# A change to a kernel

A Trainium2 kernel in Tile. Each change is traced through the code before it is run; then its result is given, and at the end why.

## The inputs

From the reference program:

~~~python
D_MODEL = 1024
BATCH = 1
SEQ = 512
DEPTH = 1
ROPE_THETA = 10000.0
NORM_EPS = 1e-6
GN_EPS = 1e-5
RET_HEADS = 4
RET_DK = 64
RET_DV = 128
RET_CHUNK = 128
NSA_HEADS = 8
NSA_KV_HEADS = 2
NSA_DK = 64
NSA_GROUP = NSA_HEADS // NSA_KV_HEADS
CMP_BLOCK = 32
CMP_STRIDE = 16
CMP_HID = 256
SLC_BLOCK = 64
SLC_TOPK = 16
SLC_LOCAL = 2
WINDOW = 512
NSA_QBLOCK = 128
SEL_BIG = 1e9
NEG = -1e30
D_RET = RET_HEADS * RET_DV
D_NSA = NSA_HEADS * NSA_DK
D_MIX = D_RET + D_NSA
RET_QK = RET_HEADS * RET_DK
NSA_KV = NSA_KV_HEADS * NSA_DK
NSA_GATES = 3 * NSA_HEADS
SPLITS = [RET_QK, RET_QK, D_RET, D_RET, D_NSA] + [NSA_KV] * 6 + [NSA_GATES]
IN_COLS = sum(SPLITS)
D_FF = 2816
CONV_WIDTH = 3
kernel_name = 'hybrid_retention_nsa_convffn_sandwich'
_drawn_inputs = setup_inputs
def setup_inputs(seed: int = 0) -> dict:
    key = jax.random.key(seed)
    ks = jax.random.split(key, 20)
    L = DEPTH
    def nrm(k, shape, scale):
        return jax.random.normal(k, shape, jnp.float32) * scale
    def gain(k, shape):
        return 1.0 + 0.02 * jax.random.normal(k, shape, jnp.float32)
    return {
        'x': nrm(ks[0], (BATCH, SEQ, D_MODEL), 1.0),
        'norm_mix_pre': gain(ks[1], (L, D_MODEL)),
        'w_in': nrm(ks[2], (L, D_MODEL, IN_COLS), D_MODEL ** -0.5),
        'ret_gn_w': gain(ks[3], (L, D_RET)),
        'cmp_k_pos': nrm(ks[4], (L, CMP_BLOCK, NSA_DK), 0.02),
        'cmp_k_w1': nrm(ks[5], (L, CMP_BLOCK * NSA_DK, CMP_HID), (CMP_BLOCK * NSA_DK) ** -0.5),
        'cmp_k_w2': nrm(ks[6], (L, CMP_HID, NSA_DK), CMP_HID ** -0.5),
        'cmp_v_pos': nrm(ks[7], (L, CMP_BLOCK, NSA_DK), 0.02),
        'cmp_v_w1': nrm(ks[8], (L, CMP_BLOCK * NSA_DK, CMP_HID), (CMP_BLOCK * NSA_DK) ** -0.5),
        'cmp_v_w2': nrm(ks[9], (L, CMP_HID, NSA_DK), CMP_HID ** -0.5),
        'w_out': nrm(ks[10], (L, D_MIX, D_MODEL), D_MIX ** -0.5),
        'norm_mix_post': gain(ks[11], (L, D_MODEL)),
        'norm_ffn_pre': gain(ks[12], (L, D_MODEL)),
        'ffn_w_up': nrm(ks[13], (L, D_MODEL, 2 * D_FF), D_MODEL ** -0.5),
        'ffn_conv': nrm(ks[14], (L, CONV_WIDTH, 2 * D_FF), CONV_WIDTH ** -0.5),
        'ffn_w_down': nrm(ks[15], (L, D_FF, D_MODEL), D_FF ** -0.5),
        'norm_ffn_post': gain(ks[16], (L, D_MODEL)),
    }
def setup_inputs(seed=0):
    import zlib
    import numpy as np
    out = dict(_drawn_inputs(seed))
    spreads = {}
    factors = {'ret_gn_w': 3.929,
     'cmp_k_pos': 64.0,
     'cmp_v_pos': 6.579,
     'norm_mix_post': 3.439,
     'norm_ffn_pre': 3.483,
     'norm_ffn_post': 17.482}
    for name, (base, spread) in spreads.items():
        noise = np.random.default_rng([zlib.crc32(name.encode()), seed]).standard_normal(out[name].shape)
        drawn = base * np.exp(spread * noise) if base else spread * noise
        out[name] = __import__('jax').numpy.asarray(drawn.astype(out[name].dtype))
    for name, factor in factors.items():
        out[name] = (out[name] * factor).astype(out[name].dtype)
    return out
~~~

## The kernel

This version passes the check below. Parts that the changes do not touch are left out, as marked.

~~~python
from contextlib import ExitStack
import numpy as np
import concourse.bacc as bacc
import concourse.bass as bass
import concourse.tile as tile
from concourse import mybir
F32 = mybir.dt.float32
F32R = mybir.dt.float32r
AF = mybir.ActivationFunctionType
ALU = mybir.AluOpType
AX = mybir.AxisListType
P = 128
D = 1024
S = 512
NT = 4
KT = 8
DFF = 2816
NF = DFF // P
NCMP = 31
NEG = -1e30
RH = 4
LOOKAHEAD = 2
TLS = False
SCALE = "ADAA"
ORDER = (0, 1, 2, 3)
QUANTA = (2, 3, 4, 5)
PRE = 6
def _rope_tables(pos, dim):
    inv = 1.0 / (10000.0 ** (np.arange(0, dim, 2, dtype=np.float32) / np.float32(dim)))
    ang = pos.astype(np.float32)[:, None] * inv.astype(np.float32)[None, :]
    c, s = np.cos(ang).astype(np.float32), np.sin(ang).astype(np.float32)
    return np.concatenate([c, c], 1), np.concatenate([-s, s], 1)
class _Pack:
    def __init__(self):
        self.parts, self.off, self.n = [], {}, 0
    def add(self, name, a):
        a = np.ascontiguousarray(a, dtype=np.float32).reshape(P, -1)
        self.off[name] = (self.n, a.shape[1])
        self.parts.append(a)
        self.n += a.shape[1]
    def array(self):
        return np.ascontiguousarray(np.concatenate(self.parts, 1))
def _constants():
    pk = _Pack()
    pk.add("ident", np.eye(P))
    c, s = _rope_tables(np.arange(S), 64)
    pk.add("C", c.reshape(NT, P, 64).transpose(1, 0, 2))
    pk.add("S", s.reshape(NT, P, 64).transpose(1, 0, 2))
    i = np.arange(P)
# ... lines 50 to 64 left out
    cc, cs = _rope_tables(np.tile(end, 4), 64)
# ... lines 66 to 76 left out
    def kpack(m, n):
        k, c = m.shape
        return np.ascontiguousarray(m.reshape(k // (P * n), n, P, c).transpose(0, 2, 1, 3))
# ... lines 80 to 96 left out
    sm = _Pack()
# ... lines 98 to 107 left out
def _body(ctx, tc, io, out, soff, coff):
    nc = tc.nc
    cp = ctx.enter_context(tc.tile_pool(name="cp", bufs=1))
    st = ctx.enter_context(tc.tile_pool(name="st", bufs=4))
    gp = ctx.enter_context(tc.tile_pool(name="gp", bufs=1))
    pp = ctx.enter_context(tc.tile_pool(name="pp", bufs=1, space=bass.MemoryType.PSUM))
    act, dve, pool, sync = nc.scalar, nc.vector, nc.gpsimd, nc.sync
    class pe:
# ... lines 116 to 118 left out
        def note(i):
            if pe.anchor is not None:
                tc.add_manual_dep(i.ins, pe.anchor, mybir.DependencyInfo(
                    mybir.DependencyClass.NoSync, mybir.DependencyReason.DATA), reason="pace")
                pe.anchor = None
            pe.last = i.ins.name
            return i
        @staticmethod
        def matmul(*a, **k):
            return pe.note(nc.tensor.matmul(*a, **k))
        @staticmethod
        def transpose(*a, **k):
            return pe.note(nc.tensor.transpose(*a, **k))
    cnt = [0]
    def nm(s):
        cnt[0] += 1
        return f"{s}_{cnt[0]}"
    def s4(shape, dt=F32, n="s"):
        return gp.tile(shape, dt, name=nm(n), tag="s4", bufs=18)
    def k8(shape, dt=F32, n="k"):
        return gp.tile(shape, dt, name=nm(n), tag="k8", bufs=5)
    def s2(shape, dt=F32, n="t"):
        return gp.tile(shape, dt, name=nm(n), tag="s2", bufs=9)
    def pt(shape, n="P"):
        return gp.tile(shape, F32, name=nm(n), tag="P", bufs=8)
    def tiny(shape, n="y"):
        return gp.tile(shape, F32, name=nm(n), tag="tiny", bufs=16)
    def acc(n="acc"):
        return pp.tile([P, 512], F32, name=nm(n), tag="acc", bufs=4)
    def mps(n="m"):
        return pp.tile([P, 512], F32, name=nm(n), tag="m", bufs=3)
    def copy(o, i, scale=None):
        if scale is None:
            act.activation(o, i, AF.Copy)
        else:
            act.activation(o, i, AF.Copy, scale=scale)
    def f(ap):
        return ap.bitcast(F32)
    pieces = []
    for nme in ("w_rg", "w_k", "w_v"):
        pieces += [(io[nme][j], (2, io[nme].shape[3])) for j in range(4)]
    for j in range(4):
        pieces += [(io["w_nq"][j], (2, 512)), (io["w1k"][j], (4, 256)), (io["w1v"][j], (4, 256))]
    for nme in ("w_rqk", "w_rv", "wo0", "wo1"):
        pieces += [(io[nme][j], (2, 512)) for j in range(4)]
    pieces += [(io["wup"][i, gv], (KT, P)) for i in range(NF) for gv in range(2)]
    pieces += [(io["wdn"][k], (1, D)) for k in range(NF)]
    ready = []
    taken = [0]
    def lo_pool(i):
        return 24 <= i < 32
    def fetch():
        i = len(ready)
        if i >= len(pieces):
            return
        src, (a, b) = pieces[i]
        raw = st.tile([P, a, b], F32, name=nm("raw"), tag="raw", bufs=2)
        parts = [slice(q, q + 1) for q in range(a)] if i == 0 else [slice(0, a)]
        for q in parts:
            sync.dma_start(raw[:, q], src[:, q])
        wh = st.tile([P, a, b], F32R, name=nm("wh"), tag="wh", bufs=4)
        wl = st.tile([P, a, b], F32R, name=nm("wl"), tag="wl", bufs=4)
        eng = pool if lo_pool(i) else dve
        for q in parts:
            copy(wh[:, q], raw[:, q])
            eng.tensor_tensor(wl[:, q], raw[:, q], f(wh[:, q]), op=ALU.subtract)
        ready.append((wh, wl))
    def nextw():
        i = taken[0]
        taken[0] += 1
        while len(ready) < min(i + 1 + LOOKAHEAD, len(pieces)):
            fetch()
        return ready[i]
    sm = cp.tile([P, io["small"].shape[1]], F32, name="sm")
    act.dma_start(sm, io["small"])
    xh, xl = [], []
    nwo = soff["nw"][0]
    for j in range(4):
        raw = s4([P, 2, S], n="xraw")
        for a in range(2):
            sync.dma_start(raw[:, a, :], io["xT"][j, :, a, :])
        h, l = s4([P, 2, S], F32R, "xh"), s4([P, 2, S], F32R, "xl")
        for a in range(2):
            sc = sm[:, nwo + 2 * j + a:nwo + 2 * j + a + 1]
            copy(h[:, a, :], raw[:, a, :], scale=sc)
            dve.scalar_tensor_tensor(l[:, a, :], raw[:, a, :], sc, f(h[:, a, :]), op0=ALU.mult, op1=ALU.subtract)
        xh.append(h)
        xl.append(l)
        if len(ready) < 4:
            fetch()
    cn = cp.tile([P, io["consts"].shape[1]], F32, name="cn")
    sync.dma_start(cn, io["consts"])
    def C(name):
        o, n = coff[name]
        return cn[:, o:o + n]
    def M(name):
        o, n = soff[name]
        return sm[:, o:o + n]
    ident = C("ident")
    mhalf = cp.tile([P, 8], F32, name="mhalf")
    pool.memset(mhalf, -0.5)
    ropeC = C("C").rearrange("p (t d) -> p t d", t=NT)
    ropeS = C("S").rearrange("p (t d) -> p t d", t=NT)
    gnw = s2([P, 512], n="gnw")
    sync.dma_start(gnw, io["gnw"].to_broadcast([P, 512]))
    def rsqrt(o, var, n):
        pool.tensor_tensor(o, var, mhalf[:, :n], op=ALU.pow)
    ss = cp.tile([P, 4], F32, name="ss")
    rstd = cp.tile([P, 4], F32, name="rstd")
    nrstd = cp.tile([P, 4], F32, name="nrstd")
    ksr = cp.tile([P, 4, RH], F32, name="ksr")
    def input_norm():
        for t in range(NT):
            raw = s4([P, D], n="xnat")
            sync.dma_start(raw, io["x"][t * P:(t + 1) * P, :])
            act.activation(raw, raw, AF.Square, accum_out=ss[:, t:t + 1])
        dve.tensor_scalar(ss, ss, 1.0 / D, 1e-6, op0=ALU.mult, op1=ALU.add)
        rsqrt(rstd, ss, 4)
        dve.tensor_scalar(nrstd, rstd, -1.0, None, op0=ALU.mult)
        dve.tensor_tensor(ksr, rstd.unsqueeze(2).to_broadcast([P, 4, RH]),
                          C("ks").unsqueeze(1).to_broadcast([P, 4, RH]), op=ALU.mult)
    def mm3(o, ah, al, bh, bl, start, stop):
        pe.matmul(o, ah, bh, start=start, stop=False)
        pe.matmul(o, ah, bl, start=False, stop=False)
        pe.matmul(o, al, bh, start=False, stop=stop)
    def chunk(lh, ll, ncols, evac, fine=8):
        n = 0
        accs = [acc() for _ in range(NT)]
        for j in range(4):
            wh, wl = nextw()
            if j < 3:
                order = [(a, t) for a in range(2) for t in range(NT)]
            else:
                order = [(a, t) for t in range(NT) for a in range(2)]
            for a, t in order:
                ts = slice(t * P, (t + 1) * P)
                mm3(accs[t][:, :ncols], lh[j][:, a, ts], ll[j][:, a, ts], wh[:, a, :], wl[:, a, :],
                    j == 0 and a == 0, j == 3 and a == 1)
                n += 1
                if n % fine == 0 and n < 32:
                    yield
                if j == 3 and a == 1:
                    evac(t, accs[t])
        yield
    def rope(o, xr, nh, t, outdup=False, split=None, eng=dve):
        ct = ropeC[:, t, :].unsqueeze(1)
        st_ = ropeS[:, t, :].unsqueeze(1)
        a = s2([P, nh, 64], n="ra")
        b = s2([P, nh, 64], n="rb")
        eng.tensor_tensor(a, xr, ct.to_broadcast([P, nh, 64]), op=ALU.mult)
        eng.tensor_tensor(b[:, :, 0:32], xr[:, :, 32:64], st_[:, :, 0:32].to_broadcast([P, nh, 32]), op=ALU.mult)
# ... lines 270 to 273 left out
        elif split:
            for i, o in enumerate(split):
                eng.tensor_tensor(o.rearrange("p (h d) -> p h d", h=4), a[:, 4 * i:4 * i + 4, :],
                                  b[:, 4 * i:4 * i + 4, :], op=ALU.add)
        else:
            eng.tensor_tensor(o, a, b, op=ALU.add)
    def transpose4(src):
        m = mps("tp").rearrange("p (a b) -> p a b", a=4)
        for q in range(4):
            pe.transpose(m[:, q, :], src(q), ident)
        return m
    G = k8([P, NT, 512], n="G")
    def ev_rg(t, a):
        act.activation(G[:, t, :], a, AF.Silu, scale=rstd[:, t:t + 1])
        pool.tensor_tensor(G[:, t, :], G[:, t, :], gnw, op=ALU.mult)
    KH, KL = k8([P, 4, S], F32R, "KH"), k8([P, 4, S], F32R, "KL")
    TC = [k8([P, 16, 2, 2, 32], F32R, "Tc") for _ in range(2)]
    for kv in range(2):
        pool.memset(f(TC[kv][64:128, :, :, :, 31:32]), 0.0)
    pos = M("pos").rearrange("p (a j) -> p a j", a=2)
    def ev_k(t, a):
        ts = slice(t * P, (t + 1) * P)
        xr = s2([P, 4, 64], n="xr")
        copy(xr, a[:, 0:256].rearrange("p (h d) -> p h d", h=4), scale=rstd[:, t:t + 1])
        kcd = s2([P, 4, 2, 64], n="kcd")
        copy(kcd, a[:, 256:512].rearrange("p (h d) -> p h d", h=4).unsqueeze(2).to_broadcast([P, 4, 2, 64]),
             scale=rstd[:, t:t + 1])
        kd = s2([P, 4, 2, 64], n="kd")
        rope(kd, xr, 4, t, outdup=True)
        m = transpose4(lambda q: kd[:, q, :, :].rearrange("p a d -> p (a d)"))
        copy(KH[:, :, ts], m)
        dve.tensor_tensor(KL[:, :, ts], m, f(KH[:, :, ts]), op=ALU.subtract)
        m = transpose4(lambda q: kcd[:, q, :, :].rearrange("p a d -> p (a d)"))
        U = s2([P, 4, 8, 16], n="U")
        mv = m.rearrange("p (kv g) (n j) -> p kv (g n) j", kv=2, j=16)
# ... lines 309 to 311 left out
        for kv in range(2):
            for half in range(2):
# ... lines 314 to 316 left out
                n1 = 8 * t + 8 - half
                r = slice(64 * half, 64 * half + 64)
                src = U[r, 2 * kv:2 * kv + 2, u0:8, :]
                hi = TC[kv][r, :, 0, :, n0:n1].rearrange("p j g n -> p g n j")
                lo = TC[kv][r, :, 1, :, n0:n1].rearrange("p j g n -> p g n j")
                copy(hi, src)
                dve.tensor_tensor(lo, src, f(hi), op=ALU.subtract)
    VV = [s4([P, 2, 4, 2, 64], F32R, "VV") for _ in range(2)]
    gates = cp.tile([P, NT, 3, 8], F32, name="gates")
    def ev_v(t, a):
        av = a[:, 0:256].rearrange("p (h d) -> p h d", h=4)
        v = VV[t // 2][:, t % 2]
        copy(v[:, :, 0, :], av, scale=rstd[:, t:t + 1])
        dve.scalar_tensor_tensor(v[:, :, 1, :], av, rstd[:, t:t + 1], f(v[:, :, 0, :]), op0=ALU.mult, op1=ALU.subtract)
        g = gates[:, t].rearrange("p a b -> p (a b)")
        act.activation(g, a[:, 256:280], AF.Exp, scale=nrstd[:, t:t + 1])
        dve.tensor_scalar(g, g, 1.0, None, op0=ALU.add)
        dve.reciprocal(g, g)
    TQ = [s4([P, 4, 2, P], F32R, "TQ") for _ in range(NT)]
    def ev_nq(t, a):
        xr = s2([P, 8, 64], n="xr")
        copy(xr, a.rearrange("p (h d) -> p h d", h=8), scale=rstd[:, t:t + 1])
        qn = s2([P, 8, 64], n="qn")
        rope(qn, xr, 8, t)
        m = transpose4(lambda q: qn[:, 2 * q:2 * q + 2, :].rearrange("p a d -> p (a d)"))
        for e in range(2):
            r = slice(64 * e, 64 * e + 64)
            z = slice(64 - 64 * e, 128 - 64 * e)
            copy(TQ[t][r, :, e, :], m[r])
            dve.tensor_tensor(TQ[t][z, :, e, :], m[r], f(TQ[t][r, :, e, :]), op=ALU.subtract)
    KC = cp.tile([P, 2, 64], F32R, name="KC")
    VC = cp.tile([P, 2, 4, 2, 64], F32R, name="VC")
    pool.memset(f(VC), 0.0)
    cacc = []
    def compress_mm(kv, j4):
        if not cacc:
            cacc.extend([pp.tile([P, 512], F32, name=nm("cacc"), tag="pv", bufs=1), mps("cacc")])
        a = cacc[kv]
        wh, wl = nextw()
        for jj in range(4):
            j = 4 * j4 + jj
            lhs = TC[kv][:, j].rearrange("p a g n -> p (a g n)")
            pe.matmul(a[:, :256], lhs, wh[:, jj, :], start=j == 0, stop=False)
            pe.matmul(a[:, :256], lhs, wl[:, jj, :], start=False, stop=j == 15)
    def compress(kv):
# ... lines 362 to 389 left out
        else:
            hT = s2([P, 2, 2, 4, 32], n="hidT")
            for hc in range(2):
                src = m[:, hc * 64:hc * 64 + 64].rearrange("p (g n) -> p g n", g=2)
                dve.tensor_copy(hT[:, hc], src.unsqueeze(2).to_broadcast([P, 2, 4, 32]))
            o = mps("vc")
            for g in range(2):
                for hc in range(2):
# ... lines 398 to 400 left out
            for h in range(4):
                r = slice(32 * h, 32 * h + 32)
                copy(VC[r, :, h, 0, :], ov[r])
                dve.tensor_tensor(VC[r, :, h, 1, :], ov[r], f(VC[r, :, h, 0, :]), op=ALU.subtract)
    y32 = [s4([P, 2, S], n="y32") for _ in range(2)]
    cadd = C("cadd").rearrange("p (t n) -> p t n", t=NT)
    cmul = C("cmul").rearrange("p (t n) -> p t n", t=NT)
    mask = C("mask")
    class Unit:
        def __init__(self, g, qb):
            self.g, self.qb, self.N = g, qb, P * (qb + 1)
            self.qts = [TQ[qb][:, 2 * g + h // 2, h % 2, :] for h in range(4)]
            self.sums, self.rr, self.nmx = tiny([P, 12], "sums"), tiny([P, 12], "rr"), tiny([P, 8], "nmx")
            self.gt = gates[:, qb, :, 4 * g:4 * g + 4]
            self.Ps, self.pv = [None, None], None
        def gate(self, b):
            s = slice(4 * b, 4 * b + 4)
            r = self.rr[:, s]
            dve.tensor_scalar(r, self.sums[:, s], 1e-30, None, op0=ALU.max)
            dve.reciprocal(r, r)
            dve.tensor_tensor(r, r, self.gt[:, b, :], op=ALU.mult)
        def soft(self, b):
            N, Ps = self.N, []
            self.Ps[b] = Ps
            def score(h):
                m = mps("s")
                pe.matmul(m[:, :N], self.qts[h], KH[:, 2 * b + self.g, :N], start=True, stop=False)
                pe.matmul(m[:, :N], self.qts[h], KL[:, 2 * b + self.g, :N], start=False, stop=True)
                p_ = pt([P, N], n="P")
                c = 4 * b + h
                dve.tensor_tensor_reduce(p_, m[:, :N], mask[:, S - N:], scale=-0.125, scalar=3e38, op0=ALU.add,
                                         op1=ALU.min, accum_out=self.nmx[:, c:c + 1])
                act.activation(p_, p_, AF.Exp, bias=self.nmx[:, c:c + 1], scale=-1.0,
                               accum_out=self.sums[:, 4 + c:5 + c])
                Ps.append(p_)
                if h == 3:
                    self.gate(b + 1)
                    for i in range(4):
                        sc = self.rr[:, 4 * (b + 1) + i:4 * (b + 1) + i + 1]
                        if SCALE[i] == "A":
                            copy(Ps[i], Ps[i], scale=sc)
                        else:
                            dve.tensor_scalar(Ps[i], Ps[i], sc, None, op0=ALU.mult)
            return [lambda h=h: score(h) for h in range(4)]
        def out(self, b):
            if self.pv is None:
                self.pv = pp.tile([P, 512], F32, name=nm("pv"), tag="pv", bufs=1)
            Ps, parts = self.Ps[b], {}
            def trans(kb):
                m = transpose4(lambda h: Ps[h][:, kb * P:(kb + 1) * P])
                ph, pl = s2([P, 4, P], F32R, "ph"), s2([P, 4, P], F32R, "pl")
                copy(ph, m)
                dve.tensor_tensor(pl, m, f(ph), op=ALU.subtract)
                parts[kb] = ph, pl
            def pvmm(kb):
                ph, pl = parts[kb]
                v = VV[kb // 2][:, kb % 2, 2 * b + self.g].rearrange("p a d -> p (a d)")
                last = b == 1 and kb == self.qb
                pe.matmul(self.pv, v, ph.rearrange("p a b -> p (a b)"), start=b == 0 and kb == 0, stop=False)
                pe.matmul(self.pv, v, pl.rearrange("p a b -> p (a b)"), start=False, stop=last)
            seq = []
            for kb in range(self.qb + 1):
                seq.append(lambda kb=kb: trans(kb))
                if kb > 0:
                    seq.append(lambda kb=kb: pvmm(kb - 1))
            seq.append(lambda: pvmm(self.qb))
            return seq
        def csoft(self):
# ... lines 469 to 473 left out
            e = gp.tile([P, 4, 32], F32, name=nm("ce"), tag="ce", bufs=2)
# ... lines 475 to 484 left out
        def cout(self):
            m = mps("ct")
            pe.transpose(m[:, 0:P], self.e.rearrange("p h n -> p (h n)"), ident)
            ch = gp.tile([P, P], F32R, name=nm("ch"), tag="ch", bufs=2)
            cl = gp.tile([P, P], F32R, name=nm("cl"), tag="ch", bufs=2)
            copy(ch, m[:, 0:P])
            dve.tensor_tensor(cl, m[:, 0:P], f(ch), op=ALU.subtract)
            for h in range(4):
                vc = VC[:, self.g, h].rearrange("p a d -> p (a d)")
                for c in (ch, cl):
                    pe.matmul(self.pv[:, h * P:(h + 1) * P], vc, c, start=False, stop=False)
        def finish(self):
            g, ts = self.g, slice(self.qb * P, self.qb * P + P)
            lo = s2([64, 512], n="pvl")
            copy(lo, self.pv[64:128, :])
            for q in range(2):
                dve.tensor_tensor(y32[g][64 * q:64 * q + 64, :, ts],
                                  self.pv[0:64, 256 * q:256 * q + 256].rearrange("p (a b) -> p a b", a=2),
                                  lo[:, 256 * q:256 * q + 256].rearrange("p (a b) -> p a b", a=2), op=ALU.add)
    RN, RQ, RK, RV, rets, yns, rdefer = [], [], [], [], [], [], []
    def ret_alloc():
        RQ.append(s4([P, NT, 2, P], n="RQ"))
        RK.append(k8([P, NT, 2, 2, P], n="RK"))
        pool.memset(RK[0][0:64, :, :, 1, :], 0.0)
        pool.memset(RK[0][64:128, :, :, 0, :], 0.0)
        RV.append(k8([P, NT, 512], n="RV"))
        RN.append(s4([P, NT, 256], n="RN"))
    def ev_rqk(t, a):
        xr = s2([P, 8, 64], n="xr")
        copy(xr[:, 0:4, :], a[:, 0:256].rearrange("p (h d) -> p h d", h=4), scale=rstd[:, t:t + 1])
        dve.tensor_tensor(xr[:, 4:8, :], a[:, 256:512].rearrange("p (h d) -> p h d", h=4),
                          ksr[:, t, :].unsqueeze(2).to_broadcast([P, 4, 64]), op=ALU.mult)
        kn, qn = RN[0][:, t, :], s2([P, 256], n="rqn")
        rope(xr, xr, 8, t, split=(qn, kn), eng=pool)
        def later():
            m = transpose4(lambda q: (qn, kn)[q // 2][:, (q % 2) * P:(q % 2 + 1) * P])
            copy(RQ[0][:, t], m[:, 0:2, :])
            for q in range(2):
                r = slice(64 * q, 64 * q + 64)
                copy(RK[0][r, t, :, q, :], m[r, 2:4, :])
        rdefer.append(later)
    def ev_rv(t, a):
        copy(RV[0][:, t, :], a, scale=rstd[:, t:t + 1])
    yh, yl = [], []
    def y_alloc():
        for _ in range(4):
            yh.append(s4([P, 2, S], F32R, "yh"))
            yl.append(s4([P, 2, S], F32R, "yl"))
    ST = cp.tile([P, 2, 2, P], F32, name="ST")
    pool.memset(ST, 0.0)
    gC = C("gC")
    def ret_a(t):
        rq, rk, rv = RQ[0][:, t], RK[0][:, t], RV[0][:, t, :]
        m = mps("rs").rearrange("p (h i) -> p h i", h=4)
        for h in range(4):
            pe.matmul(m[:, h, :], rk[:, h // 2, h % 2, :], rq[:, h // 2, :], start=True, stop=True)
        yield
        sT = s2([P, 4, P], n="sT")
        dve.tensor_tensor(sT, m, C("rmask").unsqueeze(1).to_broadcast([P, 4, P]), op=ALU.mult)
        yield
        o = acc("ro").rearrange("p (h e) -> p h e", h=4)
        for h in range(4):
            pe.matmul(o[:, h, :], sT[:, h, :], rv[:, h * P:(h + 1) * P], start=True, stop=t == 0)
            if t > 0:
                pe.matmul(o[:, h, :], rq[:, h // 2, :], ST[:, h // 2, h % 2, :], start=False, stop=True)
        if t < 3:
            kvp = mps("kv").rearrange("p (a b e) -> p a b e", a=2, b=2)
            for p in range(2):
                pe.matmul(kvp[:, p].rearrange("p b e -> p (b e)"), RN[0][:, t, p * P:(p + 1) * P],
                          rv[:, 256 * p:256 * p + 256], start=True, stop=True)
            for q in range(2):
                r = slice(64 * q, 64 * q + 64)
                if t > 0:
                    dve.tensor_tensor(ST[r, :, q, :], kvp[r, :, q, :], ST[r, :, q, :], op=ALU.add)
                else:
                    dve.tensor_copy(ST[r, :, q, :], kvp[r, :, q, :])
            for p in range(2):
                dve.tensor_scalar(ST[:, p], ST[:, p], gC[:, p:p + 1], None, op0=ALU.mult)
        bs, mv = tiny([P, 4, 6], "bs"), tiny([P, 4, 2], "mv")
        for h in range(4):
            dve.bn_stats(bs[:, h, :], o[:, h, :])
            dve.bn_aggr(mv[:, h, :], bs[:, h, :])
        rs = tiny([P, 4], "rs")
        dve.tensor_tensor(rs, mv[:, :, 1], C("xi2"), op=ALU.mult)
        dve.tensor_scalar(rs, rs, 1e-5, None, op0=ALU.add)
        rsqrt(rs, rs, 4)
        pool.tensor_tensor(rs, rs, C("xi"), op=ALU.mult)
        gv = G[:, t, :].rearrange("p (h e) -> p h e", h=4)
        pool.tensor_tensor(gv, gv, rs.unsqueeze(2).to_broadcast([P, 4, P]), op=ALU.mult)
        rets.append((o, mv, gv))
    def ret_n(t):
        o, mv, gv = rets[t]
        yn = s2([P, 4, P], n="yn")
        yns.append(yn)
        for h in range(4):
            dve.scalar_tensor_tensor(yn[:, h, :], o[:, h, :], mv[:, h, 0:1], gv[:, h, :], op0=ALU.subtract,
                                     op1=ALU.mult)
    def ret_b(t):
        ts = slice(t * P, (t + 1) * P)
        m = transpose4(lambda q: yns[t][:, q, :])
        for p in range(2):
            copy(yh[p][:, :, ts], m[:, 2 * p:2 * p + 2, :])
            dve.tensor_tensor(yl[p][:, :, ts], m[:, 2 * p:2 * p + 2, :], f(yh[p][:, :, ts]), op=ALU.subtract)
    def y_nsa():
        for g in range(2):
            copy(yh[2 + g], y32[g])
            dve.tensor_tensor(yl[2 + g], y32[g], f(yh[2 + g]), op=ALU.subtract)
    def run(gen):
        for _ in gen:
            pass
    g0 = chunk(xh, xl, 512, ev_rg)
    next(g0)
    input_norm()
    run(g0)
    run(chunk(xh, xl, 512, ev_k))
    run(chunk(xh, xl, 280, ev_v))
    gn = chunk(xh, xl, 512, ev_nq)
    for j4 in range(4):
        next(gn)
        compress_mm(0, j4)
        compress_mm(1, j4)
    run(gn)
    ret_alloc()
    def filler():
        yield from chunk(xh, xl, 512, ev_rqk, fine=2)
        for i, _ in enumerate(chunk(xh, xl, 512, ev_rv, fine=2)):
            if rdefer and i % 2 == 1:
                rdefer.pop(0)()
            yield
        y_alloc()
        for i in range(NT + 2):
            if 0 <= i - 2:
                ret_b(i - 2)
            if 0 <= i - 1 < NT:
                ret_n(i - 1)
            if i < NT:
                yield from ret_a(i)
            yield
    fl = filler()
    def weave(seq, n):
        done = 0
        for i, op in enumerate(seq):
            op()
            mark = pe.last
            while done < n * (i + 1) // len(seq):
                pe.anchor = mark
                next(fl, None)
                pe.anchor = None
                done += 1
    def step(cur, prev):
        u, b = cur if cur else (None, 0)
        seq = list(u.soft(b)) if u else []
        if b == 1:
            seq.append(u.csoft)
        if prev is not None:
            w, c = prev
            o = w.out(c)
            if c == 1:
                o.insert(min(2, len(o) - 1), w.cout)
                o.append(w.finish)
            seq += o
        weave(seq, QUANTA[u.qb if u else 3])
    if True:
        for _ in range(PRE):
            next(fl)
        compress(0)
        compress(1)
        prev = None
        for qb in ORDER:
            for g in range(2):
                u = Unit(g, qb)
                for b in range(2):
                    step((u, b), prev)
                    prev = (u, b)
        step(None, prev)
        for _ in fl:
            pass
    y_nsa()
    wpost = s4([P, D], n="wpost")
    sync.dma_start(wpost, io["bcast"][0:1, :].to_broadcast([P, D]))
    wpre = s4([P, D], n="wpre")
    sync.dma_start(wpre, io["bcast"][1:2, :].to_broadcast([P, D]))
    mix = [s4([P, D], n="mix") for _ in range(NT)]
    sm2 = cp.tile([P, NT, 2], F32, name="sm2")
    junk = cp.tile([P, 512], mybir.dt.bfloat16, name="junk")
    def ev_wo0(t, a):
        act.activation(mix[t][:, 0:512], a, AF.Copy)
        act.activation(junk, a, AF.Square, accum_out=sm2[:, t, 0:1])
    run(chunk(yh, yl, 512, ev_wo0))
    w1p = [nextw() for _ in range(4)]
    h2h = [s4([P, 2, S], F32R, "h2h") for _ in range(4)]
    h2l = [s4([P, 2, S], F32R, "h2l") for _ in range(4)]
    x2 = []
    hns = [None] * NT
    def wo1(t):
        ts = slice(t * P, (t + 1) * P)
        a = acc("wo1")
        for j in range(4):
            for b in range(2):
                mm3(a, yh[j][:, b, ts], yl[j][:, b, ts], w1p[j][0][:, b, :], w1p[j][1][:, b, :],
                    j == 0 and b == 0, j == 3 and b == 1)
        act.activation(junk, a, AF.Square, accum_out=sm2[:, t, 1:2])
        r = tiny([P, 4], "r1")
        dve.tensor_tensor(r[:, 0:1], sm2[:, t, 0:1], sm2[:, t, 1:2], op=ALU.add)
        dve.tensor_scalar(r[:, 0:1], r[:, 0:1], 1.0 / D, 1e-6, op0=ALU.mult, op1=ALU.add)
        rsqrt(r[:, 1:2], r[:, 0:1], 1)
        xr = s4([P, D], n="xres")
        sync.dma_start(xr, io["x"][ts, :])
        x2.append(mix[t])
        m0, m1 = mix[t][:, 0:512], mix[t][:, 512:1024]
        dve.scalar_tensor_tensor(m0, m0, r[:, 1:2], wpost[:, 0:512], op0=ALU.mult, op1=ALU.mult)
        dve.scalar_tensor_tensor(m1, a, r[:, 1:2], wpost[:, 512:1024], op0=ALU.mult, op1=ALU.mult)
        dve.tensor_tensor(mix[t], mix[t], xr, op=ALU.add)
        act.activation(xr, mix[t], AF.Square, accum_out=r[:, 2:3])
# ... lines 699 to 702 left out
    def h2(t):
        ts = slice(t * P, (t + 1) * P)
        for q in range(2):
            m = transpose4(lambda k: hns[t][:, (4 * q + k) * P:(4 * q + k + 1) * P])
            for p in range(2):
                j = 2 * q + p
                copy(h2h[j][:, :, ts], m[:, 2 * p:2 * p + 2, :])
                dve.tensor_tensor(h2l[j][:, :, ts], m[:, 2 * p:2 * p + 2, :], f(h2h[j][:, :, ts]), op=ALU.subtract)
    cw = M("cw").rearrange("p (c w) -> p c w", w=3)
    acts = [k8([P, 4, S], n="act") for _ in range(5)]
    acts.append(s4([P, 2, S], n="act"))
    def up(a, w, c0, c1):
        wh, wl = w
        for k in range(KT):
            bh, bl = h2h[k // 2][:, k % 2, c0:c1], h2l[k // 2][:, k % 2, c0:c1]
            pe.matmul(a[:, c0:c1], wh[:, k, :], bh, start=k == 0, stop=False)
            pe.matmul(a[:, c0:c1], wh[:, k, :], bl, start=False, stop=False)
            pe.matmul(a[:, c0:c1], wl[:, k, :], bh, start=False, stop=k == KT - 1)
    def conv(a, i):
        v = s2([P, S], n="v")
        copy(v, a, scale=cw[:, i, 2:3])
        dve.scalar_tensor_tensor(v[:, 1:], a[:, :S - 1], cw[:, i, 1:2], v[:, 1:], op0=ALU.mult, op1=ALU.add)
        dve.scalar_tensor_tensor(v[:, 2:], a[:, :S - 2], cw[:, i, 0:1], v[:, 2:], op0=ALU.mult, op1=ALU.add)
        return v
    def glu(i, ag, av):
        g = conv(ag, i)
        act.activation(g, g, AF.Gelu_apprx_tanh)
        v = conv(av, NF + i)
        dve.tensor_tensor(acts[i // 4][:, i % 4, :], g, v, op=ALU.mult)
# ... lines 732 to 754 left out
    dacc += [[mps("d"), mps("d")], [mps("d"), pp.tile([P, 512], F32, name=nm("d"), tag="pv", bufs=1)]]
    TAIL = 4
    def split_act(k):
        src = acts[k // 4][:, k % 4, :]
        ah, al = s2([P, S], F32R, "ah"), s2([P, S], F32R, "al")
        copy(ah, src)
        dve.tensor_tensor(al, src, f(ah), op=ALU.subtract)
        return ah, al
    def down(t, k, A, W):
        ts = slice(t * P, (t + 1) * P)
        (ah, al), (wh, wl) = A, W
        for c in range(2):
            cs = slice(c * 512, c * 512 + 512)
            mm3(dacc[t][c], ah[:, ts], al[:, ts], wh[:, 0, cs], wl[:, 0, cs], k == 0, k == NF - 1)
    for k in range(NF - TAIL):
        W = nextw()
        A = split_act(k)
        for t in range(NT):
            down(t, k, A, W)
    tail = []
# ... lines 775 to 777 left out
        ts = slice(t * P, (t + 1) * P)
# ... lines 779 to 795 left out
def kernel(**inputs):
    from concourse.bass_utils import run_bass_kernel_spmd
    arrays, soff, coff = _layout(inputs)
    nc = bacc.Bacc("TRN2", target_bir_lowering=False, num_devices=1)
    io = {k: nc.dram_tensor(k, v.shape, F32, kind="ExternalInput").ap() for k, v in arrays.items()}
    out = nc.dram_tensor("out_0_dram", (S, D), F32, kind="ExternalOutput").ap()
    with tile.TileContext(nc, schedule_with_timeline_sim=TLS) as tc, ExitStack() as ctx:
        _body(ctx, tc, io, out, soff, coff)
    r = run_bass_kernel_spmd(nc, [arrays], core_ids=[0])
    return r.results[0]["out_0_dram"].reshape(1, S, D)
~~~

## The check

Each version is built for the chip and then run in the instruction-level simulator with its race detector on. The run must end, and the outputs must be finite and agree with the reference within bounds. A version can fail by a data race, a semaphore race, a deadlock, NaN or inf, wrong values, a read of memory that it has not written, or a refusal by the build. The simulator fills memory that was never written with NaN and refuses most reads of bytes that still belong to an earlier tile. Tile gives a tile its slot at its first write; tiles of one tag take their slots in the order in which the code first writes them, while other ready work may be reordered; a deadlock over slots is found when the kernel is built.

## Change 1, to the kernel above

~~~diff
--- before.py
+++ after.py
@@ -20,10 +20,10 @@
 NEG = -1e30
 RH = 4
 LOOKAHEAD = 2
-TLS = False
+TLS = True
 SCALE = "ADAA"
 ORDER = (0, 1, 2, 3)
-QUANTA = (2, 3, 4, 5)
+QUANTA = (3, 4, 5, 5)
 PRE = 6
 def _rope_tables(pos, dim):
     inv = 1.0 / (10000.0 ** (np.arange(0, dim, 2, dtype=np.float32) / np.float32(dim)))
@@ -138,9 +138,9 @@
     def k8(shape, dt=F32, n="k"):
         return gp.tile(shape, dt, name=nm(n), tag="k8", bufs=5)
     def s2(shape, dt=F32, n="t"):
-        return gp.tile(shape, dt, name=nm(n), tag="s2", bufs=9)
+        return gp.tile(shape, dt, name=nm(n), tag="s2", bufs=10)
     def pt(shape, n="P"):
-        return gp.tile(shape, F32, name=nm(n), tag="P", bufs=8)
+        return gp.tile(shape, F32, name=nm(n), tag="P", bufs=10)
     def tiny(shape, n="y"):
         return gp.tile(shape, F32, name=nm(n), tag="tiny", bufs=16)
     def acc(n="acc"):
@@ -155,12 +155,14 @@
     def f(ap):
         return ap.bitcast(F32)
     pieces = []
-    for nme in ("w_rg", "w_k", "w_v"):
+    for nme in ("w_k", "w_v"):
         pieces += [(io[nme][j], (2, io[nme].shape[3])) for j in range(4)]
     for j in range(4):
         pieces += [(io["w_nq"][j], (2, 512)), (io["w1k"][j], (4, 256)), (io["w1v"][j], (4, 256))]
-    for nme in ("w_rqk", "w_rv", "wo0", "wo1"):
+    for nme in ("w_rqk", "w_rv", "w_rg", "wo0", "wo1"):
         pieces += [(io[nme][j], (2, 512)) for j in range(4)]
+    nwo = len(pieces)
+    wide = set(range(nwo - 4, nwo)) | {nwo + 3}
     pieces += [(io["wup"][i, gv], (KT, P)) for i in range(NF) for gv in range(2)]
     pieces += [(io["wdn"][k], (1, D)) for k in range(NF)]
     ready = []
@@ -176,8 +178,12 @@
         parts = [slice(q, q + 1) for q in range(a)] if i == 0 else [slice(0, a)]
         for q in parts:
             sync.dma_start(raw[:, q], src[:, q])
-        wh = st.tile([P, a, b], F32R, name=nm("wh"), tag="wh", bufs=4)
-        wl = st.tile([P, a, b], F32R, name=nm("wl"), tag="wl", bufs=4)
+        if i in wide:
+            both = k8([P, 2, a, b], F32R, "wb")
+            wh, wl = both[:, 0], both[:, 1]
+        else:
+            wh = st.tile([P, a, b], F32R, name=nm("wh"), tag="wh", bufs=3)
+            wl = st.tile([P, a, b], F32R, name=nm("wl"), tag="wl", bufs=3)
         eng = pool if lo_pool(i) else dve
         for q in parts:
             copy(wh[:, q], raw[:, q])
@@ -192,14 +198,14 @@
     sm = cp.tile([P, io["small"].shape[1]], F32, name="sm")
     act.dma_start(sm, io["small"])
     xh, xl = [], []
-    nwo = soff["nw"][0]
+    nw0 = soff["nw"][0]
     for j in range(4):
         raw = s4([P, 2, S], n="xraw")
         for a in range(2):
             sync.dma_start(raw[:, a, :], io["xT"][j, :, a, :])
         h, l = s4([P, 2, S], F32R, "xh"), s4([P, 2, S], F32R, "xl")
         for a in range(2):
-            sc = sm[:, nwo + 2 * j + a:nwo + 2 * j + a + 1]
+            sc = sm[:, nw0 + 2 * j + a:nw0 + 2 * j + a + 1]
             copy(h[:, a, :], raw[:, a, :], scale=sc)
             dve.scalar_tensor_tensor(l[:, a, :], raw[:, a, :], sc, f(h[:, a, :]), op0=ALU.mult, op1=ALU.subtract)
         xh.append(h)
@@ -219,13 +225,14 @@
     pool.memset(mhalf, -0.5)
     ropeC = C("C").rearrange("p (t d) -> p t d", t=NT)
     ropeS = C("S").rearrange("p (t d) -> p t d", t=NT)
-    gnw = s2([P, 512], n="gnw")
+    gnw = cp.tile([P, 512], F32, name="gnw")
     sync.dma_start(gnw, io["gnw"].to_broadcast([P, 512]))
     def rsqrt(o, var, n):
         pool.tensor_tensor(o, var, mhalf[:, :n], op=ALU.pow)
     ss = cp.tile([P, 4], F32, name="ss")
     rstd = cp.tile([P, 4], F32, name="rstd")
     nrstd = cp.tile([P, 4], F32, name="nrstd")
+    hrstd = cp.tile([P, 4], F32, name="hrstd")
     ksr = cp.tile([P, 4, RH], F32, name="ksr")
     def input_norm():
         for t in range(NT):
@@ -235,22 +242,25 @@
         dve.tensor_scalar(ss, ss, 1.0 / D, 1e-6, op0=ALU.mult, op1=ALU.add)
         rsqrt(rstd, ss, 4)
         dve.tensor_scalar(nrstd, rstd, -1.0, None, op0=ALU.mult)
+        dve.tensor_scalar(hrstd, rstd, 0.5, None, op0=ALU.mult)
         dve.tensor_tensor(ksr, rstd.unsqueeze(2).to_broadcast([P, 4, RH]),
                           C("ks").unsqueeze(1).to_broadcast([P, 4, RH]), op=ALU.mult)
     def mm3(o, ah, al, bh, bl, start, stop):
         pe.matmul(o, ah, bh, start=start, stop=False)
         pe.matmul(o, ah, bl, start=False, stop=False)
         pe.matmul(o, al, bh, start=False, stop=stop)
-    def chunk(lh, ll, ncols, evac, fine=8):
+    def chunk(lh, ll, ncols, evac, fine=8, tail=1):
         n = 0
         accs = [acc() for _ in range(NT)]
-        for j in range(4):
-            wh, wl = nextw()
-            if j < 3:
-                order = [(a, t) for a in range(2) for t in range(NT)]
+        for j in range(5 - tail):
+            if j < 4 - tail:
+                W = {j: nextw()}
+                order = [(j, a, t) for a in range(2) for t in range(NT)]
             else:
-                order = [(a, t) for t in range(NT) for a in range(2)]
-            for a, t in order:
+                W = {q: nextw() for q in range(j, 4)}
+                order = [(q, a, t) for t in range(NT) for q in range(j, 4) for a in range(2)]
+            for j, a, t in order:
+                wh, wl = W[j]
                 ts = slice(t * P, (t + 1) * P)
                 mm3(accs[t][:, :ncols], lh[j][:, a, ts], ll[j][:, a, ts], wh[:, a, :], wl[:, a, :],
                     j == 0 and a == 0, j == 3 and a == 1)
@@ -282,10 +292,14 @@
         for q in range(4):
             pe.transpose(m[:, q, :], src(q), ident)
         return m
-    G = k8([P, NT, 512], n="G")
+    G = []
     def ev_rg(t, a):
-        act.activation(G[:, t, :], a, AF.Silu, scale=rstd[:, t:t + 1])
-        pool.tensor_tensor(G[:, t, :], G[:, t, :], gnw, op=ALU.mult)
+        g = G[0][:, t, :]
+        th = s2([P, 512], n="th")
+        act.activation(th, a, AF.Tanh, scale=hrstd[:, t:t + 1])
+        copy(g, a, scale=hrstd[:, t:t + 1])
+        dve.scalar_tensor_tensor(g, th, 1.0, g, op0=ALU.add, op1=ALU.mult)
+        pool.tensor_tensor(g, g, gnw, op=ALU.mult)
     KH, KL = k8([P, 4, S], F32R, "KH"), k8([P, 4, S], F32R, "KL")
     TC = [k8([P, 16, 2, 2, 32], F32R, "Tc") for _ in range(2)]
     for kv in range(2):
@@ -322,16 +336,15 @@
                 copy(hi, src)
                 dve.tensor_tensor(lo, src, f(hi), op=ALU.subtract)
     VV = [s4([P, 2, 4, 2, 64], F32R, "VV") for _ in range(2)]
-    gates = cp.tile([P, NT, 3, 8], F32, name="gates")
+    igates = cp.tile([P, NT, 3, 8], F32, name="igates")
     def ev_v(t, a):
         av = a[:, 0:256].rearrange("p (h d) -> p h d", h=4)
         v = VV[t // 2][:, t % 2]
         copy(v[:, :, 0, :], av, scale=rstd[:, t:t + 1])
         dve.scalar_tensor_tensor(v[:, :, 1, :], av, rstd[:, t:t + 1], f(v[:, :, 0, :]), op0=ALU.mult, op1=ALU.subtract)
-        g = gates[:, t].rearrange("p a b -> p (a b)")
+        g = igates[:, t].rearrange("p a b -> p (a b)")
         act.activation(g, a[:, 256:280], AF.Exp, scale=nrstd[:, t:t + 1])
         dve.tensor_scalar(g, g, 1.0, None, op0=ALU.add)
-        dve.reciprocal(g, g)
     TQ = [s4([P, 4, 2, P], F32R, "TQ") for _ in range(NT)]
     def ev_nq(t, a):
         xr = s2([P, 8, 64], n="xr")
@@ -411,29 +424,31 @@
             self.g, self.qb, self.N = g, qb, P * (qb + 1)
             self.qts = [TQ[qb][:, 2 * g + h // 2, h % 2, :] for h in range(4)]
             self.sums, self.rr, self.nmx = tiny([P, 12], "sums"), tiny([P, 12], "rr"), tiny([P, 8], "nmx")
-            self.gt = gates[:, qb, :, 4 * g:4 * g + 4]
+            self.gt = igates[:, qb, :, 4 * g:4 * g + 4]
             self.Ps, self.pv = [None, None], None
         def gate(self, b):
             s = slice(4 * b, 4 * b + 4)
             r = self.rr[:, s]
-            dve.tensor_scalar(r, self.sums[:, s], 1e-30, None, op0=ALU.max)
+            dve.scalar_tensor_tensor(r, self.sums[:, s], 1e-30, self.gt[:, b, :], op0=ALU.max, op1=ALU.mult)
             dve.reciprocal(r, r)
-            dve.tensor_tensor(r, r, self.gt[:, b, :], op=ALU.mult)
         def soft(self, b):
             N, Ps = self.N, []
             self.Ps[b] = Ps
-            def score(h):
-                m = mps("s")
-                pe.matmul(m[:, :N], self.qts[h], KH[:, 2 * b + self.g, :N], start=True, stop=False)
-                pe.matmul(m[:, :N], self.qts[h], KL[:, 2 * b + self.g, :N], start=False, stop=True)
-                p_ = pt([P, N], n="P")
-                c = 4 * b + h
-                dve.tensor_tensor_reduce(p_, m[:, :N], mask[:, S - N:], scale=-0.125, scalar=3e38, op0=ALU.add,
-                                         op1=ALU.min, accum_out=self.nmx[:, c:c + 1])
-                act.activation(p_, p_, AF.Exp, bias=self.nmx[:, c:c + 1], scale=-1.0,
-                               accum_out=self.sums[:, 4 + c:5 + c])
-                Ps.append(p_)
-                if h == 3:
+            n = max(1, 512 // N) if N <= 256 else 1
+            def score(h0):
+                m = mps("s")[:, :n * N].rearrange("p (h k) -> p h k", h=n)
+                pg = pt([P, n, N], n="P")
+                for i in range(n):
+                    pe.matmul(m[:, i, :], self.qts[h0 + i], KH[:, 2 * b + self.g, :N], start=True, stop=False)
+                    pe.matmul(m[:, i, :], self.qts[h0 + i], KL[:, 2 * b + self.g, :N], start=False, stop=True)
+                for i in range(n):
+                    c = 4 * b + h0 + i
+                    dve.tensor_tensor_reduce(pg[:, i, :], m[:, i, :], mask[:, S - N:], scale=-0.125, scalar=3e38,
+                                             op0=ALU.add, op1=ALU.min, accum_out=self.nmx[:, c:c + 1])
+                    act.activation(pg[:, i, :], pg[:, i, :], AF.Exp, bias=self.nmx[:, c:c + 1], scale=-1.0,
+                                   accum_out=self.sums[:, 4 + c:5 + c])
+                    Ps.append(pg[:, i, :])
+                if h0 + n == 4:
                     self.gate(b + 1)
                     for i in range(4):
                         sc = self.rr[:, 4 * (b + 1) + i:4 * (b + 1) + i + 1]
@@ -441,7 +456,7 @@
                             copy(Ps[i], Ps[i], scale=sc)
                         else:
                             dve.tensor_scalar(Ps[i], Ps[i], sc, None, op0=ALU.mult)
-            return [lambda h=h: score(h) for h in range(4)]
+            return [lambda h=h: score(h) for h in range(0, 4, n)]
         def out(self, b):
             if self.pv is None:
                 self.pv = pp.tile([P, 512], F32, name=nm("pv"), tag="pv", bufs=1)
@@ -501,6 +516,7 @@
                 dve.tensor_tensor(y32[g][64 * q:64 * q + 64, :, ts],
                                   self.pv[0:64, 256 * q:256 * q + 256].rearrange("p (a b) -> p a b", a=2),
                                   lo[:, 256 * q:256 * q + 256].rearrange("p (a b) -> p a b", a=2), op=ALU.add)
+            y_nsa(g, self.qb)
     RN, RQ, RK, RV, rets, yns, rdefer = [], [], [], [], [], [], []
     def ret_alloc():
         RQ.append(s4([P, NT, 2, P], n="RQ"))
@@ -509,6 +525,7 @@
         pool.memset(RK[0][64:128, :, :, 0, :], 0.0)
         RV.append(k8([P, NT, 512], n="RV"))
         RN.append(s4([P, NT, 256], n="RN"))
+        G.append(k8([P, NT, 512], n="G"))
     def ev_rqk(t, a):
         xr = s2([P, 8, 64], n="xr")
         copy(xr[:, 0:4, :], a[:, 0:256].rearrange("p (h d) -> p h d", h=4), scale=rstd[:, t:t + 1])
@@ -569,7 +586,7 @@
         dve.tensor_scalar(rs, rs, 1e-5, None, op0=ALU.add)
         rsqrt(rs, rs, 4)
         pool.tensor_tensor(rs, rs, C("xi"), op=ALU.mult)
-        gv = G[:, t, :].rearrange("p (h e) -> p h e", h=4)
+        gv = G[0][:, t, :].rearrange("p (h e) -> p h e", h=4)
         pool.tensor_tensor(gv, gv, rs.unsqueeze(2).to_broadcast([P, 4, P]), op=ALU.mult)
         rets.append((o, mv, gv))
     def ret_n(t):
@@ -585,18 +602,21 @@
         for p in range(2):
             copy(yh[p][:, :, ts], m[:, 2 * p:2 * p + 2, :])
             dve.tensor_tensor(yl[p][:, :, ts], m[:, 2 * p:2 * p + 2, :], f(yh[p][:, :, ts]), op=ALU.subtract)
-    def y_nsa():
-        for g in range(2):
-            copy(yh[2 + g], y32[g])
-            dve.tensor_tensor(yl[2 + g], y32[g], f(yh[2 + g]), op=ALU.subtract)
+    early = []
+    def y_nsa(g, qb):
+        if not yh:
+            early.append((g, qb))
+            return
+        ts = slice(qb * P, qb * P + P)
+        copy(yh[2 + g][:, :, ts], y32[g][:, :, ts])
+        dve.tensor_tensor(yl[2 + g][:, :, ts], y32[g][:, :, ts], f(yh[2 + g][:, :, ts]), op=ALU.subtract)
     def run(gen):
         for _ in gen:
             pass
-    g0 = chunk(xh, xl, 512, ev_rg)
+    g0 = chunk(xh, xl, 512, ev_k)
     next(g0)
     input_norm()
     run(g0)
-    run(chunk(xh, xl, 512, ev_k))
     run(chunk(xh, xl, 280, ev_v))
     gn = chunk(xh, xl, 512, ev_nq)
     for j4 in range(4):
@@ -605,13 +625,23 @@
         compress_mm(1, j4)
     run(gn)
     ret_alloc()
+    mix = []
+    sm2 = cp.tile([P, NT, 2], F32, name="sm2")
+    junk = cp.tile([P, 512], mybir.dt.bfloat16, name="junk")
+    def ev_wo0(t, a):
+        mix.append(s4([P, D], n="mix"))
+        copy(mix[t][:, 0:512], a)
+        act.activation(junk, a, AF.Square, accum_out=sm2[:, t, 0:1])
     def filler():
         yield from chunk(xh, xl, 512, ev_rqk, fine=2)
         for i, _ in enumerate(chunk(xh, xl, 512, ev_rv, fine=2)):
             if rdefer and i % 2 == 1:
                 rdefer.pop(0)()
             yield
+        yield from chunk(xh, xl, 512, ev_rg, fine=2)
         y_alloc()
+        for u in early:
+            y_nsa(*u)
         for i in range(NT + 2):
             if 0 <= i - 2:
                 ret_b(i - 2)
@@ -620,6 +650,7 @@
             if i < NT:
                 yield from ret_a(i)
             yield
+        yield from chunk(yh, yl, 512, ev_wo0, fine=2, tail=2)
     fl = filler()
     def weave(seq, n):
         done = 0
@@ -659,18 +690,10 @@
         step(None, prev)
         for _ in fl:
             pass
-    y_nsa()
     wpost = s4([P, D], n="wpost")
     sync.dma_start(wpost, io["bcast"][0:1, :].to_broadcast([P, D]))
     wpre = s4([P, D], n="wpre")
     sync.dma_start(wpre, io["bcast"][1:2, :].to_broadcast([P, D]))
-    mix = [s4([P, D], n="mix") for _ in range(NT)]
-    sm2 = cp.tile([P, NT, 2], F32, name="sm2")
-    junk = cp.tile([P, 512], mybir.dt.bfloat16, name="junk")
-    def ev_wo0(t, a):
-        act.activation(mix[t][:, 0:512], a, AF.Copy)
-        act.activation(junk, a, AF.Square, accum_out=sm2[:, t, 0:1])
-    run(chunk(yh, yl, 512, ev_wo0))
     w1p = [nextw() for _ in range(4)]
     h2h = [s4([P, 2, S], F32R, "h2h") for _ in range(4)]
     h2l = [s4([P, 2, S], F32R, "h2l") for _ in range(4)]
~~~

### Trace

1. Hunks in order.
- `TLS = True`: scheduler option. `QUANTA = (3, 4, 5, 5)`: how many `next(fl)` calls each `weave` makes.
- Tags: `s2` 9→10, `P` 8→10, `wh` and `wl` 4→3 each.
- `pieces`: `w_rg` moves behind `w_rv`; `wide` sends pieces to tag `k8`. `nwo` is reused and the norm offset becomes `nw0`.
- `gnw` moves to `cp`; `hrstd` is new.
- `chunk` gains `tail`.
- `G` is allocated later; `ev_rg` uses Tanh.
- `gates` becomes `igates` (inverse), with `gate` fused.
- `score` groups heads into one PSUM bank of tag `m`.
- `y_nsa` becomes per (g, qb), called from `finish`, with an `early` list.
- `filler` gains the `w_rg` chunk and the `wo0` chunk (`tail=2`); `mix` is allocated inside `ev_wo0`.

2. Space. `s2` tiles are 2 KiB: +2048. `P`: +4096. `wh` and `wl`: −8192. `gnw`: +2048. The net is 0 plus `hrstd`, a few bytes padded. The widths of `sm` and `cn` come from left-out code, so no total can be formed; growth is negligible.

3. Piece indices. `w_k` 0-3, `w_v` 4-7, nq/w1k/w1v 8-19, rqk 20-23, rv 24-27, rg 28-31, wo0 32-35, wo1 36-39, so `nwo` = 40 and `wide` = {36..39, 43}. The order of `nextw` calls (k, v, nq with compress, rqk, rv, rg, wo0, w1p) matches. `lo_pool` now covers rv and rg: SBUF operands only, legal for GpSimd. `both` is [P,2,2,512] or [P,2,8,128], 8 KiB, the size of a `k8` slot.

4. Does `k8` run out? KH, KL, TC0, TC1 and RK fill 5 slots; RV and G follow once TC0 and TC1 have had their last `compress_mm`. Pieces 36 and 37 are fetched while wo0 takes 34 and 35, after `ret_a(3)` and `ret_n(3)`, so the slots of RK, RV and G are coming free. 38, 39 and 43 come after the attention, when KH and KL are done. `acts[0]` needs a finished `wo1`. No cycle shows in the printed lines; the code between `glu` and `dacc` is left out.

5. Do three `wh` slots suffice? At start-up four pieces are fetched; the fourth waits for the matmuls of piece 0, which need only `xh[0]`, `xl[0]` and piece 0. Afterwards one taken piece plus two ahead makes three. This closes for the printed part.

6. `score`: for N=128, n=4, so 4·128 = 512 fp32, one bank. Each group's `start=True` clears the bank's bits, not its data (the Trainium skill's PSUM page), and the earlier group is already complete, so no partial sum is lost. `gate` gives 1/(max(sum,1e-30)·(1+e^-x)), equal to the old product; operands are [P,4] in SBUF. `csoft` is partly left out.

7. `ev_rg`: th = tanh(x/2), g = x/2, (th+1)·g = x·sigmoid(x), which is Silu. `hrstd` is written in `input_norm`, before `ev_rg` runs in the filler. `gnw` is loaded before. This closes.

8. `chunk` with `tail=2`: j=0 and j=1 give n=1..16. Then `W` holds pieces 2 and 3, and the order is, for each t, (2,0),(2,1),(3,0),(3,1): t=0 has n=17..20, t=1 n=21..24, t=2 n=25..28, t=3 n=29..32. Start and stop still fall on j=0,a=0 and j=3,a=1.

9. Question: are `yh[2]` and `yh[3]` written, in code order, before these matmuls read them? The filler is pulled while units are still unfinished, so its yields must be counted.
- rqk with `fine=2`: yields at n=2..30, 15, plus the final one: 16. rv: 16. rg: 16. Total 48.
- The ret loop: i=0..3 give 2 from `ret_a` plus 1, 12; i=4,5 give 1 each. Total 14, so 62.
- wo0: call 63 covers n=1,2; call 70 ends at n=16; call 71 has j=2 of t=0; call 77 has n=29,30 (j=2, t=3); call 78 has n=31,32 (j=3, t=3).

10. Calls made by the driver. `PRE` = 6. Each `weave` ends with `done` = n, so qb=0: 4·3 = 12 (18 in all), qb=1: 16 (34), qb=2: 20 (54), qb=3: 20 (74). The final `step(None, prev)` uses `QUANTA[3]` = 5: calls 75 to 79.

11. Writers of `yh[2+g]`. Call 49, the fifth of step (g=1, b=0) at qb=2, runs `y_alloc` and drains `early`, holding (0,0) to (1,1) and (0,2), since `finish` is the last op of that step. (1,2) is written in the first step of qb=3, calls 55-59. (0,3) finishes in step (1,b=0) of qb=3, by call 69. (1,3) finishes only in the last step. So calls 71-76 (t=0,1,2) read written columns, and call 77 reads `yh[2]` columns 384:512, written by then. Only call 78 is left open.

12. The last step by hand. `w.out(1)` with qb=3 has trans 0; trans 1, pv 0; trans 2, pv 1; trans 3, pv 2; pv 3: 8 ops. `cout` is inserted at 2, making 9, and `o.append(w.finish)` makes 10. In `while done < n * (i + 1) // len(seq)` with n=5 and length 10, the thresholds are i=1→1, i=3→2, i=5→3, i=7→4, i=9→5. Call 78 is the fourth, made after op index 7; `finish` is op index 9. So the matmuls with `lh[3][:, a, 384:512]`, which are `yh[3]` and `yl[3]`, are traced before `copy(yh[2 + g][:, :, ts], ...)` for g=1, qb=3.

13. What is read? Tile derives dependences from the traced order, so the later write becomes a write after the read; nothing makes the matmul wait for it. The tiles `yh[3]` and `yl[3]` already hold slots since the early writes of (1,0), but columns 384:512 have no writer yet. Live `s4` tiles then are VV 2, TQ 4, RQ, RN and y32 2, so the eight y tiles must reuse slots of the dead xh and xl. Those bytes still belong to an earlier tile. The yield and call counts depend on no scheduler choice, so the read happens on every schedule.

14. Remaining places. `mix[0..3]` needs 4 `s4` slots: RQ and RN are done after `ret_a(3)`, and TQ[0..2] are free in the qb=3 units. The four `acc` banks for wo0 follow the last `ret_n`. Nothing more is found there.

15. Weighing. The out-of-order read in step 12 is certain. The scheduler option and the hidden FFN interleave are only possible concerns. Forecast: the simulator refuses the wo0 matmul of t=3, j=3, because it reads columns of `yh[3]`/`yl[3]` that unit (1,3) has not yet written.

Verdict before the run: it reads memory that it has not written, or goes out of bounds (chance of passing: 4 in 100).

### Result

The version read memory that it had not written, or went out of bounds.

~~~text
RuntimeError: Attempt to read data for sbuf tensor yh_418_2114 (id: 334) accessed memory that's potentially conflicting with
  - xh_2_72 (line 137, 
~~~

## Trying a fix

Step 12 found it. `yh_418` is the tile called `yh[3]` there, in call 78, and `xh_2` is `xh[0]`, whose bytes it reuses; the message is cut after line 137. The repair must trace `finish` of unit (1,3) before call 78, so only the last step's quantum changes.

~~~diff
--- before.py
+++ after.py
@@ -675,5 +675,5 @@
                 o.append(w.finish)
             seq += o
-        weave(seq, QUANTA[u.qb if u else 3])
+        weave(seq, QUANTA[u.qb] if u else 4)
     if True:
         for _ in range(PRE):
~~~

With 4 calls over 10 ops the thresholds fall after op indices 2, 4, 7 and 9, so call 78 follows `finish` at index 9. Calls 75 to 77 need no column of unit (1,3). The slots are unchanged: four `mix` tiles can take those of RQ, RN and TQ[0..2]. The remaining risk is the left-out FFN order with three `wh` slots, the piece 43 in `k8`, and the lines of `csoft` that meet inverse gates. Chance of passing: 83 in 100.

The patched version passed the check.

The run confirms that call 78 must follow `finish` of unit (1,3); the patched version was not run on a chip. The patch cures the fault and keeps all that the change moved. It takes one pull, call 79, out of the last `weave`; that call emits nothing, and the closing `for _ in fl:` now makes it. The order now rests on the yield counts; `PRE = 5` would, by the same counts, also place call 78 after `finish`. The message names no index for `yh_418`; that it is `yh[3]` follows from steps 9 to 12, by which no other `yh` tile has a column read before it is written.

## Why change 1 failed

The rule is in the stated check: most reads of bytes that still belong to an earlier tile are refused, this matmul's among them. A tile's slot, taken at its first write, does not cover columns that nothing has written yet, and a write traced after a read makes no wait for it.

Before the change `y_nsa()` stood ahead of `run(chunk(yh, yl, 512, ev_wo0))`, outside the filler, so every column was written first in code order. By the code a chip would multiply stale `xh` bytes and give wrong sums (not run).

The trace in hindsight. The forecast was right, by the real cause. Step 12, on the counts of steps 9 and 10, decided it; all of those recount correctly, and the patched version, which moves call 78 behind `finish`, agrees with them.

Step 13, "Live `s4` tiles then are VV 2, TQ 4": at call 49 the units are at qb=2, so the printed reads of `TQ[0]` and `TQ[1]` are over and two TQ remain live. That all eight y tiles "must reuse slots of the dead xh and xl" therefore did not follow, since the slots of `TQ[0]` and `TQ[1]` were open too; the message settles it for `xh_2`.

Step 5, "one taken piece plus two ahead makes three", fails for wo0 with `tail=2`: pieces 34 and 35 are held and 36 and 37 lie ahead, four in all, of which two use `wh`/`wl`.

Steps 4, 5 and 6 left left-out lines open; the patched version shows that they build and run.

To carry over. When work is moved into a filler generator pulled between other ops, count its yields against the driver's pulls and check that each tile column it reads is written earlier in code order, the last unit's `finish` included.
